# A change to a kernel

A Trainium2 kernel in raw Bass. Each change is traced through the code before it is run; then its result is given, and at the end why.

## The inputs

From the reference program:

~~~python
D_MODEL = 1024
BATCH = 1
SEQ = 512
DEPTH = 1
MIX_WIDTH = D_MODEL
SGU_WIDTH = MIX_WIDTH // 2
SGU_HEADS = 4
SGU_HEAD_DIM = SGU_WIDTH // SGU_HEADS
SGU_CHUNK = 128
RET_WIDTH = MIX_WIDTH - SGU_WIDTH
RET_HEADS = 4
RET_HEAD_DIM = RET_WIDTH // RET_HEADS
RET_CHUNK = 128
ROPE_BASE = 10000.0
IN_WIDTH = 2 * SGU_WIDTH + 4 * RET_WIDTH
IN_SPLITS = (SGU_WIDTH, 2 * SGU_WIDTH, 2 * SGU_WIDTH + RET_WIDTH,
             2 * SGU_WIDTH + 2 * RET_WIDTH, 2 * SGU_WIDTH + 3 * RET_WIDTH)
PEER_HEADS = 8
PEER_N_KEYS = 128
PEER_N_EXPERTS = PEER_N_KEYS * PEER_N_KEYS
PEER_TOPK = 16
PEER_QUERY_DIM = 256
PEER_KEY_DIM = PEER_QUERY_DIM // 2
PEER_TOKEN_BLOCK = 128
LN_EPS = 1e-5
GN_EPS = 1e-5
DEEPNORM_ALPHA = (2.0 * DEPTH) ** 0.25
DEEPNORM_BETA = (8.0 * DEPTH) ** -0.25
kernel_name = "hybrid_sgu_retention_peer_deepnorm"
_drawn_inputs = setup_inputs
def setup_inputs(seed: int = 0) -> dict:
    key = jax.random.key(seed)
    ks = jax.random.split(key, 20)
    f32 = jnp.float32
    nrm = lambda k, shape, scale: jax.random.normal(k, shape, f32) * scale
    base_decay = jnp.asarray(np.log(2.0 ** (5.0 + np.arange(RET_HEADS)) - 1.0), f32)
    return {
        "x": jax.random.normal(ks[0], (BATCH, SEQ, D_MODEL), f32),
        "w_in": nrm(ks[1], (DEPTH, D_MODEL, IN_WIDTH), D_MODEL ** -0.5),
        "sgu_ln_w": 1.0 + nrm(ks[2], (DEPTH, SGU_WIDTH), 0.02),
        "sgu_ln_b": nrm(ks[3], (DEPTH, SGU_WIDTH), 0.02),
        "sgu_w_s": nrm(ks[4], (DEPTH, SGU_HEADS, SGU_CHUNK, SGU_CHUNK), SGU_CHUNK ** -0.5),
        "sgu_b": 1.0 + nrm(ks[5], (DEPTH, SGU_HEADS, SGU_CHUNK), 0.02),
        "ret_decay_fwd": base_decay[None] + nrm(ks[6], (DEPTH, RET_HEADS), 0.05),
        "ret_decay_bwd": base_decay[None] + nrm(ks[7], (DEPTH, RET_HEADS), 0.05),
        "ret_gn_w": 1.0 + nrm(ks[8], (DEPTH, RET_WIDTH), 0.02),
        "w_out": nrm(ks[9], (DEPTH, MIX_WIDTH, D_MODEL), DEEPNORM_BETA * MIX_WIDTH ** -0.5),
        "ln1_w": 1.0 + nrm(ks[10], (DEPTH, D_MODEL), 0.02),
        "ln1_b": nrm(ks[11], (DEPTH, D_MODEL), 0.02),
        "peer_w_q": nrm(ks[12], (DEPTH, D_MODEL, PEER_HEADS * PEER_QUERY_DIM), D_MODEL ** -0.5),
        "peer_sub_keys": nrm(ks[13], (DEPTH, PEER_HEADS, 2, PEER_N_KEYS, PEER_KEY_DIM), PEER_KEY_DIM ** -0.5),
        "peer_u": nrm(ks[14], (DEPTH, PEER_N_EXPERTS, D_MODEL), D_MODEL ** -0.5),
        "peer_v": nrm(ks[15], (DEPTH, PEER_N_EXPERTS, D_MODEL), DEEPNORM_BETA),
        "ln2_w": 1.0 + nrm(ks[16], (DEPTH, D_MODEL), 0.02),
        "ln2_b": nrm(ks[17], (DEPTH, D_MODEL), 0.02),
    }
def setup_inputs(seed=0):
    import zlib
    import numpy as np
    out = dict(_drawn_inputs(seed))
    spreads = {}
    factors = {'sgu_ln_w': 3.209,
     'sgu_ln_b': 3.275,
     'sgu_b': 3.139,
     'ret_gn_w': 3.358,
     'ln2_w': 2.855,
     'ln2_b': 2.874}
    for name, (base, spread) in spreads.items():
        noise = np.random.default_rng([zlib.crc32(name.encode()), seed]).standard_normal(out[name].shape)
        drawn = base * np.exp(spread * noise) if base else spread * noise
        out[name] = __import__('jax').numpy.asarray(drawn.astype(out[name].dtype))
    for name, factor in factors.items():
        out[name] = (out[name] * factor).astype(out[name].dtype)
    return out
~~~

## The kernel

This version passes the check below. Parts that the changes do not touch are left out, as marked.

~~~python
import numpy as np
import concourse.bass as bass
from concourse import mybir
from contextlib import ExitStack
P = 128
SEQ, D = 512, 1024
NT = SEQ // P
KC = D // P
GW = 512
HEADS = 4
PH, TOPK, NK = 8, 16, 128
RING = 6
TILE0 = 4
ZSTAT_ROW = 272
GATHERED = 2
GUNITS = GATHERED * PH
DENSE = (NT - GATHERED) * P
HALF = NK // 2
DPAIRS = 4
FILL = list(range(16, HALF)) + list(range(16))
ROWS = GUNITS * TOPK
GROUPS = DENSE // 8
LAG = 2 * TOPK
EARLY = 6
EARLY_STEP = 16 * EARLY // GROUPS
LATE = HALF // 2 - EARLY
ROUND_ROW = 80
FIRST_ROWS = 3
QUARTER = HALF // 2
TEAMS = DENSE // 16
SPREAD = ((1, 0), (1, 1))
def team_rows(r, s):
    first = {(0, 1): ROUND_ROW + 1, (1, 0): ROUND_ROW + 31, (1, 1): ROUND_ROW + 61}[r, s]
    return [first + m * 15 // 8 for m in range(TEAMS)]
def teams_after(n):
    return [(r, s, m) for r, s in SPREAD for m, row in enumerate(team_rows(r, s)) if row == n]
def products_after(n):
    return [k for k in range(HALF // 2) if n == team_rows(1, 1)[0] + (k + 2) * 15 // 8]
def sequence(r, n):
    if n < HALF:
        return n if r == 0 else HALF + n - 2 * LATE if n >= 2 * LATE else 2 * HALF + 2 * EARLY + n
    return 2 * HALF * r + n + (2 * EARLY if r == 0 else 0)
SEQUENCE = sorted((sequence(r, n), r, n) for r in range(2) for n in range(0, 2 * HALF, 2))
def chosen_before(n):
    units = []
    if n % TOPK == 2 and n // TOPK + 2 < GUNITS:
        units.append(n // TOPK + 2)
    if n >= 8 and (n - 8) % 3 == 0 and (n - 8) // 3 < DENSE // P * PH:
        units.append(GUNITS + (n - 8) // 3)
    return units
BATCH = 4
WIDE = 4
PAIRS = WIDE * TOPK + (TOPK - WIDE) * WIDE
HEAD_ORDER = list(range(TILE0, PH)) + list(range(TILE0))
ALPHA = 2.0 ** 0.25
EPS = 1e-5
SCALE = float(P) ** -0.5
STRIP = 2 * SEQ - P
NEG = -3.0e38
PIECES = 2
GATE_SCALE = 2.0 ** 14
GV, GU, GQ, GK, GRV, GG = range(6)
GROUP_COL = {GV: 512, GU: 0, GQ: 1024, GK: 1536, GRV: 2048, GG: 2560}
WRING = 4
WPART = 4
def static_jobs():
    jobs = []
    def add(kind, *arg, by):
        jobs.append((kind, arg, by))
    def split(g, *parts):
        for c in parts:
            jobs.append(("split", (g, c), None))
    def transposed(t):
        add("xT", t, 0, by="dve")
        add("xT", t, 1, by="dve")
    transposed(0)
    split(GV, 0)
    transposed(1)
    split(GV, 1, 2, 3)
    for t in range(NT):
        add("gv", t, by="act")
        if t + 2 < NT:
            transposed(t + 2)
        if t in (1, 2):
            split(GU, 2 * (t - 1), 2 * (t - 1) + 1)
    add("wsT", by="act")
    for q in range(4):
        add("keysT", q, by="dve")
    for c in range(4):
        add("gu", c, by="act")
        if c < 2:
            split(GQ, 2 * c, 2 * c + 1)
    for h in range(HEADS):
        add("mix", h, by="dve")
    for i in range(2 * NT):
        w, t = divmod(i, NT)
        add("qk", w, t, by="dve")
        if i:
            add("qkT", *divmod(i - 1, NT), by="act")
        if t in (1, 2):
            split(GK + w, 2 * t - 2, 2 * t - 1)
    for t in range(NT):
        add("rv", t, by="act")
        if t == 0:
            add("qkT", 1, NT - 1, by="act")
        if t < 2:
            split(GG, 2 * t, 2 * t + 1)
    def score(h):
        for m in range(NT):
            add("score", h, m, by="dve")
    score(0)
    add("rg", 0, by="act")
    score(1)
    add("rg", 1, by="act")
    add("read", 0, by="dve")
    add("rg", 2, by="act")
    add("rg", 3, by="act")
    score(2)
    add("read", 1, by="dve")
    score(3)
    jobs.append(("norm", (1,), None))
    add("read", 2, by="dve")
    add("read", 3, by="dve")
    jobs.append(("norm", (3,), None))
    add("outA", 0, 0, by="dve")
    add("outA", 0, 1, by="dve")
    for h in range(HEADS):
        add("rT", h, by="act")
    front = len(jobs)
    for kind, *arg in (("out", 0, 0), ("out", 0, 1), ("outA", 1, 0), ("hT", 0, 0), ("hT", 0, 1),
                       ("query0", 0), ("keys0", 0), ("query0", 1), ("keys0", 1), ("outA", 1, 1),
                       ("out", 1, 0), ("out", 1, 1), ("out", 2, 0), ("out", 2, 1), ("query0", 2), ("keys0", 2),
                       ("out", 3, 0), ("out", 3, 1), ("query0", 3), ("keys0", 3),
                       ("hT", 1, 0), ("hT", 1, 1), ("hT", 2, 0), ("hT", 2, 1), ("hT", 3, 0), ("hT", 3, 1)):
        add(kind, *arg, by="dve" if kind in ("out", "outA") else "act")
    for t in range(GATHERED):
        jobs.append(("scale", (t,), None))
    for n in range(PH):
        add("query", n, 0, by="act")
        if n:
            add("keys", n - 1, 0, by="act")
        add("query", n, 1, by="act")
        if n:
            add("keys", n - 1, 1, by="act")
    add("keys", PH - 1, 0, by="act")
    add("keys", PH - 1, 1, by="act")
    during = {(0, 2): 0, (0, 9): 1, (0, 20): 2, (0, 28): 3, (1, 5): 8, (1, 12): 9, (1, 21): 10}
    def dense_first_half(r):
        for n in range(LATE if r == 1 else HALF // 2):
            if r == 1 and n < TEAMS:
                add("team", 1, 1, n, by="act")
                if n + 1 < TEAMS:
                    jobs.append(("onehot", (1, n + 1), None))
            add("act", r, n, by="act" if r == 0 else "dve")
            if (r, n) in during:
                jobs.append(("gelu", (during[r, n],), None))
            if (r, n) == (0, 24):
                jobs.append(("gates", (), None))
            if (r, n) == (0, 29):
                add("selT", 0, by="act")
                add("selT", 1, by="act")
    def gate_round():
        waiting = []
        for n in range(GROUPS):
            jobs.append(("half", (n,), None))
            while waiting and waiting[0] <= EARLY_STEP * (n - 1):
                add("act", 1, LATE + waiting.pop(0) // 16 - 1, by="dve")
            add("gate", n, by="dve")
            jobs.append(("early", (n,), None))
            if EARLY_STEP * (n + 1) // 16 > EARLY_STEP * n // 16:
                waiting.append(EARLY_STEP * (n + 1) // 16 * 16)
        for done in waiting:
            add("act", 1, LATE + done // 16 - 1, by="dve")
    def dense_second_half(r, units):
        for u in units:
            jobs.append(("gelu", (u,), None))
        if r == 0:
            jobs.append(("onehot", (0, 0), None))
        for n in range(HALF):
            if r == 0 and n >= QUARTER + 1 and (n - QUARTER) % 2:
                m = (n - QUARTER) // 2
                add("team", 1, 0, m, by="act")
                jobs.append(("onehot", divmod(m + 1, TEAMS), None))
                if m in between:
                    jobs.append(("gelu", (between[m],), None))
            jobs.append(("expert", (r, n), None))
    between = {1: 6, 9: 7}
    dense_first_half(0)
    gate_round()
    dense_second_half(0, range(4, 6))
    dense_first_half(1)
    dense_second_half(1, range(11, GUNITS))
    placed, used, n_front, n_score, n_late = [], [0] * 8, 0, 0, 0
    scoring = late = False
    for i, (kind, arg, by) in enumerate(jobs):
        if kind in ("split", "norm", "scale", "gelu", "gates", "expert", "onehot", "half", "early"):
            placed.append((kind, arg, by, None, None))
            continue
        if kind == "out" and arg[0] < 2:
            b, n = next((b, n) for k, a, _, b, n in placed if k == "outA" and a == arg)
            placed.append((kind, arg, by, b, n))
            continue
        scoring = scoring or kind == "score"
        b = n_front % 8
        n_front += 1
        late = late or kind == "outA"
        if kind == "outA":
            b = 2 * arg[0] + arg[1]
        elif kind == "read":
            b = 4 + arg[0]
        elif kind == "gate":
            b = 4 + arg[0] % 2
        elif kind == "act" and arg[0] == 1 and arg[1] >= LATE:
            b = 6 + arg[1] % 2
        elif scoring and not late:
            b = n_score % 4
            n_score += 1
        elif late:
            b = 4 + n_late % 4
            n_late += 1
        placed.append((kind, arg, by, b, used[b]))
        used[b] += 1
    return placed, used, front
def layer(nc, x, w_in, sgu_ln_w, sgu_ln_b, sgu_w_s, sgu_b, decay_fwd, decay_bwd, gn_w, w_out, ln1_w, ln1_b,
          w_q, sub_keys, peer_u, peer_v, ln2_w, ln2_b, rope, u_pairs, v_pairs, out):
    f32, i32 = mybir.dt.float32, mybir.dt.int32
    u32 = mybir.dt.uint32
    f32r = mybir.dt.float32r
    bf16 = mybir.dt.bfloat16
    f16 = mybir.dt.float16
    ALU, ACT = mybir.AluOpType, mybir.ActivationFunctionType
    AX = mybir.AxisListType
    JOBS, USED, FRONT = static_jobs()
    BANK = {(kind,) + arg: (b, n) for kind, arg, _, b, n in JOBS}
    TEAM = [("team",) + rs + (m,) for rs in SPREAD for m in range(TEAMS)]
    TEAM0 = {rs: k * TEAMS for k, rs in enumerate(SPREAD)}
    ctx = ExitStack()
    with ctx:
        def sb(name, shape, dt=f32):
            return ctx.enter_context(nc.sbuf_tensor(name, shape, dt))
        def sem(name):
            return ctx.enter_context(nc.semaphore(name))
        def parts(name, shape):
            with nc.sbuf_tensor(name, shape, f32r) as view:
                return view
        wparts = parts("weight_parts", [P, WRING * KC * GW])[:, :].rearrange("p (s k n) -> p s k n", s=WRING, k=KC)
        big = sb("big", [P, 16 * D])
        wring = big[:, :].rearrange("p (s k n) -> p s k n", s=WRING, k=KC)
        rows = big[:, :].rearrange("p (s n) -> p s n", n=D)
        urow = [rows[:, s, :] for s in range(RING)]
        vrow = [rows[:, 8 + s, :] for s in range(RING)]
        xlo = parts("x_lo", [P, NT * D])[:, :].rearrange("p (t k n) -> p t k n", t=NT, k=KC)
        xh = sb("xh", [P, NT * D])
        spare_acts = sb("spare_acts", [P, 1024])
        xhi = parts("x_hi", [P, KC * SEQ])[:, :].rearrange("p (k n) -> p k n", k=KC)
        xT = sb("xT", [P, KC, SEQ])
        def w_lo(g):
            return wparts[:, 2 * (g % 2), :, :]
        def w_hi(g):
            return wparts[:, 2 * (g % 2) + 1, :, :]
        def w_full(g):
            return wring[:, 2 * (g % 2), :, :]
        prob1 = big[:, 0:2048].rearrange("p (m n) -> p m n", m=NT)
        rnorm = big[:, 2048:4096].rearrange("p (h n) -> p h n", h=HEADS)
        y = sb("y", [P, NT * D])
        strip = y[:, 0:HEADS * STRIP].rearrange("p (h n) -> p h n", h=HEADS)
        pool_mem = sb("pool_mem", [P, 20480])
        S = pool_mem[:, 0:8192]
        mix1 = pool_mem[:, 8192:12288]
        qk1 = pool_mem[:, 12288:16384]
        lnp = pool_mem[:, 16384:18432].rearrange("p (a n) -> p a n", a=2)
        keysT = pool_mem[:, 18432:20480].rearrange("p (q n) -> p q n", q=2 * PH)
        X = pool_mem[:, 4096:20480].rearrange("p (i n) -> p i n", i=HALF)
        lnp2 = S[:, 0:2048].rearrange("p (a n) -> p a n", a=2)
        S4 = S.rearrange("p (t q n) -> p t q n", t=NT, q=2 * PH)
        rv = S[:, 0:2048].rearrange("p (t n) -> p t n", t=NT)
        gate = S[:, 2048:4096].rearrange("p (t n) -> p t n", t=NT)
        keys_raw = S[:, 2048:4096].rearrange("p (q n) -> p q n", q=2 * PH)
        gains = S[:, 4096:6144].rearrange("p (g n) -> p g n", g=4)
        prob0 = S[:, 6144:8192].rearrange("p (m n) -> p m n", m=NT)
        ws_raw = S[:, 6144:6656].rearrange("p (h n) -> p h n", h=HEADS)
        tmp = S[:, 6144:8192].rearrange("p (m n) -> p m n", m=NT)
        prob = [prob0, prob1]
        mixT = mix1.rearrange("p (k n) -> p k n", k=KC)
        vln = mixT[:, 4:8, :]
        ahead, behind = (mix1[:, 2048 + 1024 * i:2048 + 1024 * i + STRIP] for i in range(2))
        acc_rows = [y[:, t * D:(t + 1) * D] for t in range(GATHERED)]
        qh0 = y[:, 2 * D:2 * D + 512].rearrange("p (s q n) -> p s q n", s=2, q=2)
        qh = mix1[:, D:3 * D].rearrange("p (s q n) -> p s q n", s=2, q=2)
        qkT = qk1.rearrange("p (a h n) -> p a h n", a=2, h=HEADS)
        wq = qk1.rearrange("p (s k n) -> p s k n", s=2, k=KC)
        wr = sb("wr", [P, 1024])
        wsT = wr[:, 0:512].rearrange("p (h n) -> p h n", h=HEADS)
        ropet = wr[:, 512:1024].rearrange("p (t a n) -> p t a n", t=NT, a=2)
        xT1 = xT[:, :, :].rearrange("p k n -> p (k n)")
        hT = xT1.rearrange("p (a k n) -> p a k n", a=2, k=KC)
        dring = [y[:, 2048:4096], big[:, 6 * D:8 * D], big[:, 14 * D:16 * D], xT1[:, 0:2048]]
        ohj = wr[:, :].bitcast(f16).rearrange("p (b q n t) -> p b q n t", b=2, q=2, t=4)
        lookd = wr[:, :].bitcast(bf16)
        ohi = sb("ohi", [P, 2, 2, PIECES, HALF, 4], f16)
        grid = sb("grid", [P, NK, 4], f16)
        table = sb("table", [P, TOPK, TOPK], bf16)
        work = sb("work", [P, 512])
        lookg = work[:, 0:256].bitcast(bf16)
        ohi16 = ohi[:].rearrange("p b q c n t -> p b (q c n t)").rearrange(
            "p b (q c n t) -> p b q c n t", q=4, c=PIECES, t=4)
        alpha_ident = ohi[:].rearrange("p b q c n t -> p (b q c n t)")[:, 0:2 * P].bitcast(f32)
        eq16 = work[:, 0:256].bitcast(f16).rearrange("p (q n t) -> p q n t", q=4, t=4)
        eqi = [work[:, 256 * k:256 * k + 256].bitcast(f16).rearrange("p (q n t) -> p q n t", q=2, t=4)
               for k in range(2)]
        ident = sb("ident", [P, P])
        zstat = sb("zstat", [P, 5, 2])
        zsum, zmean, zvar, zscale, zshift = (zstat[:, k, :] for k in range(5))
        zsq = [pool_mem[:, 4096 + a * D:4096 + (a + 1) * D] for a in range(2)]
        iota = sb("iota", [P, NK])
        dec = sb("dec", [P, 10, 2 * HEADS])
        st = sb("st", [P, 8, 6])
        mv = sb("mv", [P, 8, 2])
        nw = sb("nw", [P, 4, 8])
        top = sb("top", [P, 2, TOPK])
        topi = sb("topi", [P, BATCH + 1, 2, TOPK], u32)
        pos = sb("pos", [P, BATCH + 1, TOPK], u32)
        posab = sb("posab", [P, BATCH, 2, TOPK], u32)
        topb = sb("topb", [P, BATCH, 2, TOPK, 4], bf16)
        posb = sb("posb", [P, BATCH, 2, TOPK], bf16)
        pick = sb("pick", [P, 2, TOPK])
        best = sb("best", [P, GUNITS, TOPK])
        idx = sb("idx", [P, GUNITS, TOPK], i32)
        negmax = sb("negmax", [P, GUNITS])
        esum = sb("esum", [P, GUNITS])
        rsum = sb("rsum", [P, GUNITS])
        dots = sb("dots", [P, 4, TOPK])
        wgt = sb("wgt", [P, 2, TOPK])
        sel = sb("sel", [P, 2, 2, PH, TOPK])
        ohl = sel[:].rearrange("p a b h k -> p (a b h k)").bitcast(f16).rearrange("p (q n t) -> p q n t", q=2, t=4)
        gated = sb("gated", [P, 2 * PH, TOPK])
        minus_key = gated[:].rearrange("p u k -> p (u k)")
        dsum = sb("dsum", [P, 2 * PH])
        selT = sb("selT", [P, 2, DENSE], f16)
        pieces = sb("pieces", [P, DENSE // 4, PIECES, 4], f16)
        gateT = [work[:, 256:512], work[:, 0:256]]
        early_acts = [xh[:, GATHERED * D + 512 * k:GATHERED * D + 512 * k + 512] for k in range(4)] + [
            spare_acts[:, 512 * k:512 * k + 512] for k in range(EARLY - 4)]
        ps = ctx.enter_context(nc.psum_tensor("ps", [P, 8, 512], f32))
        acc = [ps[:, 2 * k:2 * k + 2, :].rearrange("p a n -> p (a n)") for k in range(2)]
        full = [sem(f"bank_full{b}") for b in range(8)]
        free = [sem(f"bank_free{b}") for b in range(8)]
        s_x = [sem(f"x_loaded{t}") for t in range(NT)]
        s_w = [[sem(f"weights_loaded{s}_{c}") for c in range(WPART)] for s in range(2)]
        s_whi, s_gvlo, s_wlo = sem("weights_hi_ready"), sem("weights_gv_lo_ready"), sem("weights_lo_ready")
        s_wo = [sem(f"w_out_loaded{s}") for s in range(2)]
        s_wdone = sem("weights_used")
        s_ws, s_keys, s_rope = sem("ws_loaded"), sem("keys_loaded"), sem("rope_loaded")
        s_gain, s_dec, s_ln = sem("gains_loaded"), sem("decay_loaded"), sem("ln_loaded")
        s_const = sem("constants_ready")
        s_xhi, s_xT = sem("xT_hi_ready"), sem("xT_ready")
        s_wsT, s_keysT = sem("wsT_ready"), sem("keysT_ready")
# ... lines 358 to 395 left out
        def w_low(engine, g, c):
            ks = slice(c * KC // WPART, (c + 1) * KC // WPART)
            return engine.tensor_tensor(w_lo(g)[:, ks, :], w_full(g)[:, ks, :], w_hi(g)[:, ks, :].bitcast(f32),
                                        ALU.subtract)
        block = ctx.enter_context(nc.Block())
        @block.sync
        def _(sp):
            def load_group(g, parts=range(WPART)):
                if g >= 2:
                    sp.wait_ge(s_wdone, g - 1)
                c0, n = GROUP_COL[g], KC // WPART
                for c in parts:
                    sp.dma_start(w_full(g)[:, c * n:(c + 1) * n, :], w_in3[:, c * n:(c + 1) * n, c0:c0 + GW]
                                 ).then_inc(s_w[g % 2][c], 16)
            def load_x(t):
                sp.dma_start(xh[:, t * D:(t + 1) * D], x[0, t * P:(t + 1) * P, :]).then_inc(s_x[t], 16)
# ... lines 412 to 442 left out
            def load_pair(p):
# ... lines 444 to 448 left out
                elif p == 3:
                    sp.wait_ge(s_wqd, TILE0 + PH)
                elif p >= DPAIRS:
                    _, r0, n0 = SEQUENCE[p - DPAIRS]
                    if n0 >= HALF:
                        sp.wait_ge(s_vblkd, r0 * HALF + n0 - HALF + 2)
                    else:
                        bank, used_ = BANK["act", r0, n0 // 2]
                        sp.wait_ge(full[bank], used_ + 1)
                if n < HALF:
                    src = u_pairs[(r * HALF + (FILL[n] if r == 0 else n)) // 2]
                else:
                    src = v_pairs[(r * HALF + n - HALF) // 2]
                sp.dma_start(dring[p % DPAIRS], src).then_inc(s_blk[p % DPAIRS], 16)
            for p in range(HALF + EARLY):
                load_pair(p)
            sp.wait_ge(s_best, PH)
            sp.dma_start(lnp2[:, 0, :], ln2_w[0].partition_broadcast(P)).then_inc(s_ln, 16)
            sp.dma_start(lnp2[:, 1, :], ln2_b[0].partition_broadcast(P)).then_inc(s_ln, 16)
# ... lines 468 to 501 left out
            def gather_u(n):
                u, e = divmod(n, TOPK)
                if e == 0:
                    pool.wait_ge(s_idx, u + 1)
                if n >= RING:
                    pool.wait_ge(s_dot, n - RING + 1)
                nc.gpsimd.indirect_dma_start(urow[n % RING], None, peer_u2,
                                             bass.IndirectOffsetOnAxis(ap=idx[:, u, e:e + 1], axis=0)
                                             ).then_inc(s_u[n % RING], 16)
            def gather_v(n):
                u, e = divmod(n, TOPK)
                if n == 0:
                    pool.wait_ge(s_wdone, 8)
                if n >= RING:
                    pool.wait_ge(s_vadd, n - RING + 1)
                nc.gpsimd.indirect_dma_start(vrow[n % RING], None, peer_v2,
                                             bass.IndirectOffsetOnAxis(ap=idx[:, u, e:e + 1], axis=0)
                                             ).then_inc(s_v[n % RING], 16)
# ... lines 520 to 525 left out
        def _(act):
            A = nc.scalar
            def copy(dst, src):
                return A.activation(dst, src, ACT.Copy)
            def exps(u):
                act.wait_ge(s_best, u + 1)
                A.activation(best[:, u, :], best[:, u, :], ACT.Exp, bias=negmax[:, u:u + 1],
                             accum_out=esum[:, u:u + 1]).then_inc(s_exp, 1)
# ... lines 534 to 536 left out
            for kind, arg, by, b, n in JOBS:
# ... lines 538 to 556 left out
                if kind == "onehot":
# ... lines 558 to 564 left out
                    continue
                if kind == "gelu":
                    u = arg[0]
                    exps(u)
# ... lines 569 to 575 left out
                if kind == "split":
# ... lines 577 to 580 left out
                    continue
                if by != "act" and kind not in ("xT", "act"):
                    continue
                act.wait_ge(full[b], n + 1)
# ... lines 585 to 630 left out
                elif kind == "query":
                    n_, p = arg
                    t0 = 0 if HEAD_ORDER[n_] >= TILE0 else 1
                    copy(qh[:, n_ % 2, p, t0 * P:], bank[:, t0 * P:]).then_inc(free[b], 1)
                    A.drain().then_inc(s_qh, 1)
                elif kind == "keys":
                    n_, p = arg
                    h = HEAD_ORDER[n_]
                    t0 = 0 if h >= TILE0 else 1
                    copy(S4[:, t0:, 2 * h + p, :], bank4[:, t0:, :]).then_inc(free[b], 1)
                    A.drain().then_inc(s_sc, 1)
                elif kind == "act" and arg[0] == 0:
                    n_ = arg[1]
                    i = FILL[2 * n_]
                    if i == 0:
                        act.wait_ge(s_chosen, 2 * PH)
                    if i == 48:
                        act.wait_ge(s_h, 2 * NT)
# ... lines 649 to 695 left out
        def _(dve):
            V = nc.vector
            fence = V.drain
            def rstd(var, n, post=None):
# ... lines 700 to 711 left out
                for _ in range(3):
                    fence()
                    if n == 1:
                        V.scalar_tensor_tensor(a, r, neg_half, r, ALU.mult, ALU.mult)
                    else:
                        V.tensor_tensor(a, r, r, ALU.mult)
                        fence()
# ... lines 719 to 723 left out
            def layer_norm(z, w, b, done=None, known=0):
# ... lines 725 to 731 left out
                for i in range(n):
# ... lines 733 to 735 left out
                    last = V.scalar_tensor_tensor(z[:, c], z[:, c], r, b[:, c], ALU.mult, ALU.add)
                    if done is not None and i < n - 1:
                        last.then_inc(done, 1)
                return last
# ... lines 740 to 861 left out
            def residual(t, half):
                b, n = BANK["out", t, half]
                if half == 0:
                    dve.wait_ge(s_x[t], 32)
                dve.wait_ge(full[b], n + 1)
                z = xh[:, t * D + half * 512:t * D + half * 512 + 512]
                V.scalar_tensor_tensor(z, z, ALPHA, ps[:, b, :], ALU.mult, ALU.add).then_inc(free[b], 1)
            def first_norm(t, known=0):
                fence()
                layer_norm(xh[:, t * D:(t + 1) * D], lnp[:, 0, :], lnp[:, 1, :], s_h, known).then_inc(s_h, 1)
            def top16(src, values, index, spare):
                V.max(values[:, 0:8], src)
                fence()
                V.max_index(index[:, 0:8], values[:, 0:8], src)
                V.match_replace(spare, values[:, 0:8], src, NEG)
                fence()
                V.max(values[:, 8:16], spare)
                fence()
                V.max_index(index[:, 8:16], values[:, 8:16], spare)
            def choose(scores, values, slot, pruned):
                cand = work[:, 0:PAIRS if pruned else 256]
                spare = work[:, 256:512]
                for p in range(2):
                    top16(scores[:, p, :], top[:, p, :], topi[:, slot, p, :], spare[:, p * NK:(p + 1) * NK])
                fence()
                for a0, a1, width in ((0, WIDE, TOPK), (WIDE, TOPK, WIDE)) if pruned else ((0, TOPK, TOPK),):
                    c = a0 * TOPK
                    a = top[:, 0, a0:a1].unsqueeze(2).broadcast_to([P, a1 - a0, width])
# ... lines 890 to 892 left out
                fence()
                top16(cand, values, pos[:, slot, :], spare[:, 0:cand.shape[-1]])
                fence()
            def positions():
                p = posb[:, 0, :, :]
                V.tensor_scalar(posab[:, 0, 0, :], pos[:, BATCH, :], 4, None, ALU.logical_shift_right)
                V.tensor_scalar(posab[:, 0, 1, :], pos[:, BATCH, :], 15, None, ALU.bitwise_and)
                fence()
                V.tensor_copy(p, posab[:, 0])
# ... lines 902 to 935 left out
            def choose_gathered(u):
                t, h = divmod(u, PH)
                if t == 0 and h < TILE0:
                    dve.wait_ge(s_sc0, h + 1)
                elif t == 0:
                    dve.wait_ge(s_sc, 2 * (h - TILE0) + 2)
                else:
                    dve.wait_ge(s_sc, 2 * PH)
                choose(S4[:, t, 2 * h:2 * h + 2, :], best[:, u, :], BATCH, False)
                positions()
# ... lines 946 to 949 left out
            def choose_dense(n):
                i, a = divmod(n, 2)
                h = HEAD_ORDER[i]
                dve.wait_ge(s_sc, 2 * i + 2)
                choose(S4[:, GATHERED + a, 2 * h:2 * h + 2, :], gated[:, a * PH + h, :], n % BATCH, True)
                fence().then_inc(s_chosen, 1)
                if n % BATCH == BATCH - 1:
                    pruned_positions()
                    look_up(slice(0, BATCH), lookd,
                            lambda s: sel[:, s % 2, :, HEAD_ORDER[(n - BATCH + 1 + s) // 2], :])
            def dense_offsets():
                V.tensor_copy(dsum[:], gated[:, :, 0])
                fence()
                V.tensor_tensor(gated[:], gated[:], dsum[:].unsqueeze(2).broadcast_to([P, 2 * PH, TOPK]),
                                ALU.subtract).then_inc(s_off, 1)
            def dense_gates():
                dve.wait_ge(s_dexp, 1)
                V.tensor_reduce(dsum[:], gated[:], AX.X, ALU.add)
                fence()
                V.tensor_scalar(dsum[:], dsum[:], 1.0 / GATE_SCALE, None, ALU.mult)
                fence()
                V.reciprocal(dsum[:], dsum[:])
                fence()
                V.tensor_tensor(gated[:], gated[:], dsum[:].unsqueeze(2).broadcast_to([P, 2 * PH, TOPK]),
                                ALU.mult).then_inc(s_gates, 1)
            def product_row(n):
                u, e = divmod(n, TOPK)
                dve.wait_ge(s_u[n % RING], 16 * (1 + n // RING))
                V.tensor_tensor_reduce(out=urow[n % RING], in0=urow[n % RING],
                                       in1=xh[:, u // PH * D:(u // PH + 1) * D], scale=1.0, scalar=0.0,
                                       op0=ALU.mult, op1=ALU.add, accum_out=dots[:, u % 4, e:e + 1]).then_inc(s_dot, 1)
            def weights(u):
                dve.wait_ge(s_exp, u + 1)
                V.reciprocal(rsum[:, u:u + 1], esum[:, u:u + 1])
                fence()
                dve.wait_ge(s_gel, u + 1)
                V.scalar_tensor_tensor(wgt[:, u % 2, :], dots[:, u % 4, :], rsum[:, u:u + 1], best[:, u, :],
                                       ALU.mult, ALU.mult)
                fence()
            def add_row(n):
                u, e = divmod(n, TOPK)
                t = u // PH
                if n == 0:
                    dve.wait_ge(s_y, GATHERED)
                if e == 0:
                    weights(u)
                dve.wait_ge(s_v[n % RING], 16 * (1 + n // RING))
                V.scalar_tensor_tensor(acc_rows[t], vrow[n % RING], wgt[:, u % 2, e:e + 1], acc_rows[t],
                                       ALU.mult, ALU.add).then_inc(s_vadd, 1)
                fence()
            def both(part, width):
                return part.unsqueeze(1).broadcast_to([P, 2, width, 4])
            def spread(row, n, width):
                return selT[:, row, 8 * n:8 * n + 8].rearrange("p (q t) -> p q t", q=2).unsqueeze(2).broadcast_to(
                    [P, 2, width, 4])
            def first_key(n):
                V.tensor_tensor(eqi[n % 2], spread(0, n, HALF), both(grid[:, 0:HALF, :], HALF), ALU.is_equal)
            def gate_rows(n):
                if n + 1 < GROUPS:
                    first_key(n + 1)
                V.tensor_tensor(ohj[:, n % 2, 0:1], spread(1, n, NK)[:, 0:1], both(grid[:], NK)[:, 0:1], ALU.is_equal)
                V.tensor_tensor(ohi[:, n % 2].rearrange("p q c n t -> p q c (n t)"),
                                eqi[n % 2].rearrange("p q n t -> p q (n t)").unsqueeze(2).broadcast_to(
                                    [P, 2, PIECES, HALF * 4]),
                                pieces[:, 2 * n:2 * n + 2].rearrange("p q c t -> p (q c) t").unsqueeze(2).broadcast_to(
                                    [P, 2 * PIECES, HALF, 4]), ALU.mult)
                fence().then_inc(s_oh, 1)
# ... lines 1017 to 1033 left out
            def gate_pieces():
                for c in range(PIECES):
                    piece = pieces[:, :, c, :]
                    whole, rest = (gateT[k % 2].rearrange("p (g t) -> p g t", t=4) for k in (c, c + 1))
                    V.tensor_copy(piece, whole)
                    if c < PIECES - 1:
                        fence()
                        V.tensor_tensor(rest, whole, piece, ALU.subtract)
                    fence()
            def dense_weights(n):
                b, used_ = BANK["gate", n]
                dve.wait_ge(full[b], used_ + 1)
                if n == 0:
                    dve.wait_ge(s_act, 1)
                x3 = X[:, :, 8 * n:8 * n + 8]
                V.scalar_tensor_tensor(x3, ps[:, b, :].rearrange("p (t i) -> p i t", t=8), 1.0 / GATE_SCALE, x3,
                                       ALU.mult, ALU.mult).then_inc(free[b], 1)
            def gated_gelu(n):
                b, _ = BANK["act", 1, n]
                if n % TEAMS == 0:
                    dve.wait_ge(s_gx, n // TEAMS + 1)
                x3 = X[:, 2 * n:2 * n + 2, :]
                if n >= LATE:
                    dve.wait_ge(s_early, n - LATE + 1)
                    V.tensor_tensor(x3, early_acts[n - LATE].rearrange("p (i n) -> p i n", i=2), x3, ALU.mult
                                    ).then_inc(s_earlyd, 1)
                    return
                dve.wait_ge(s_gl, n + 1)
                V.tensor_tensor(x3, ps[:, b, :].rearrange("p (i n) -> p i n", i=2), x3, ALU.mult).then_inc(free[b], 1)
            def dense_scale():
                dve.wait_ge(s_zvar, 1)
                V.tensor_scalar(zvar[:], zvar[:], 1.0 / D, None, ALU.mult)
                r = rstd(zvar[:], 2)
                V.tensor_copy(zscale[:], r)
                V.tensor_tensor(zshift[:], zmean[:], r, ALU.mult)
                fence().then_inc(s_zstat, 1)
            def dense_outputs():
                for k in range(4):
                    dve.wait_ge(s_zn, k + 1)
                    z = xh[:, (2 * GATHERED + k) * 512:(2 * GATHERED + k + 1) * 512]
                    c = slice(k % 2 * 512, (k % 2 + 1) * 512)
                    V.tensor_tensor(z, z, lnp2[:, 0, c], ALU.mult)
                    fence()
                    V.tensor_tensor(z, z, lnp2[:, 1, c], ALU.add).then_inc(s_zout, 1)
            def finish(z):
                return layer_norm(z, lnp2[:, 0, :], lnp2[:, 1, :], s_ln2)
# ... lines 1080 to 1100 left out
            for n in range(ROWS + LAG):
                for c in chosen_before(n) if n < ROWS else ():
                    if c < GUNITS:
                        choose_gathered(c)
                    else:
                        choose_dense(c - GUNITS)
                if n == 54:
                    dense_offsets()
                if n == 67:
                    dense_gates()
                if n == ROUND_ROW:
                    dve.wait_ge(s_selT, 2)
                    gate_pieces()
# ... lines 1114 to 1129 left out
                if n == ZSTAT_ROW:
                    dense_scale()
                if n == PH * TOPK + LAG:
                    dve.wait_ge(s_ln, 64)
                    finish(acc_rows[0]).then_inc(s_ln2, 1)
# ... lines 1135 to 1138 left out
        def _(pe):
            T = nc.tensor
            def product(dst, lhs, rhs, n):
                for i in range(n):
                    last = T.matmul(dst, lhs(i), rhs(i), start=(i == 0), stop=(i == n - 1))
                return last
            def project(dst, g, first, x_of, w_of, x_left=True):
                xs, ws = (lambda k: x_of(xhi4, k), lambda k: x_of(xlo, k)), (w_hi(g), w_lo(g))
                for n, (xp, wp) in enumerate(((0, 0), (1, 0), (0, 1))):
                    for k in range(KC):
                        if first and k % (KC // WPART) == 0 and n != 1:
# ... lines 1150 to 1152 left out
                            elif g == GV:
                                pe.wait_ge(s_gvlo, c + 1)
                            else:
                                pe.wait_ge(s_wlo, WPART * (g - 1) + c + 1)
                        a, b_ = xs[xp](k), w_of(ws[wp], k)
                        last = T.matmul(dst, *((a, b_) if x_left else (b_, a)),
                                        start=(n == 0 and k == 0), stop=(n == 2 and k == KC - 1))
                return last
            def project_tokens(dst, g, t):
                return project(dst, g, t == 0, lambda x_, k: x_[:, t, k, :], lambda w_, k: w_[:, k, :])
            def group(half):
                pe.wait_ge(s_wo[half], 16)
                return wring[:, 2 + half, :, :]
            xhi4 = xhi.rearrange("p k (t n) -> p t k n", t=NT)
            def block_of(r, n):
                pair, side = divmod(sequence(r, n), 2)
                pe.wait_ge(s_blk[pair % DPAIRS], 16 * (1 + pair // DPAIRS))
                return dring[pair % DPAIRS][:, side * D:(side + 1) * D]
            pe.wait_ge(s_const, 3)
            for kind, arg, by, b, n in JOBS:
                if kind in ("split", "norm", "scale", "gelu", "gates", "onehot", "half"):
                    continue
                if kind == "early":
                    for m in range(EARLY_STEP * arg[0], EARLY_STEP * (arg[0] + 1)):
# ... lines 1177 to 1180 left out
                        cols = block_of(1, 2 * n_ + q).rearrange("p (k n) -> p k n", k=KC)
                        last = T.matmul(ps[:, b, q * DENSE:(q + 1) * DENSE], cols[:, k, :], hT[:, 1, k, :],
                                        start=(k == 0), stop=(k == KC - 1))
                        if q == 1 and k == KC - 1:
# ... lines 1185 to 1188 left out
                if kind == "expert":
# ... lines 1190 to 1204 left out
                    continue
                if n and not (kind == "out" and arg[0] < 2):
                    pe.wait_ge(free[b], n)
                bank = ps[:, b, :]
# ... lines 1209 to 1253 left out
                elif kind in ("rv", "rg"):
                    t = arg[0]
                    last = project_tokens(bank, GRV if kind == "rv" else GG, t)
                    used = t == NT - 1
                elif kind == "score":
# ... lines 1259 to 1316 left out
                elif kind == "query":
                    i_, p = arg
                    n_ = TILE0 + i_
                    t0 = 0 if HEAD_ORDER[i_] >= TILE0 else 1
                    if p == 0:
                        pe.wait_ge(s_wq[n_ % 2], 16 * (n_ // 2 + 1))
# ... lines 1323 to 1328 left out
                elif kind == "keys":
                    i_, p = arg
                    h = HEAD_ORDER[i_]
                    pe.wait_ge(s_qh, 2 * i_ + p + 1)
                    for t in range(0 if h >= TILE0 else 1, NT):
                        last = T.matmul(bank4[:, t, :], qh[:, i_ % 2, p, t * P:(t + 1) * P],
                                        keysT[:, 2 * h + p, :], start=True, stop=True)
                elif kind == "act":
                    r, n_ = arg
                    for q in range(2):
                        cols = block_of(r, 2 * n_ + q).rearrange("p (k n) -> p k n", k=KC)
                        last = product(bank[:, q * DENSE:(q + 1) * DENSE], lambda k: cols[:, k, :],
                                       lambda k: hT[:, 1, k, :], KC)
                elif kind == "selT":
# ... lines 1343 to 1351 left out
                    T.transpose(bank4[:, 1, :], sel[:, a, 1].rearrange("p h k -> p (h k)"), ident[:])
                    last = T.transpose(bank4[:, 2, :], gated[:, a * PH:(a + 1) * PH, :].rearrange("p h k -> p (h k)"),
                                       ident[:])
                elif kind == "gate":
# ... lines 1356 to 1364 left out
                elif kind == "team":
                    r, s, m = arg
                    g = TEAM0[r, s] + m
                    for t in range(16):
                        hot = ohj[:, g % 2] if t < 8 else ohl
                        if t == 0:
                            pe.wait_ge(s_oh, GROUPS + g + 1)
# ... lines 1372 to 1387 left out
_INS = ["x", "w_in", "sgu_ln_w", "sgu_ln_b", "sgu_w_s", "sgu_b", "ret_decay_fwd", "ret_decay_bwd", "ret_gn_w",
        "w_out", "ln1_w", "ln1_b", "peer_w_q", "peer_sub_keys", "peer_u", "peer_v", "ln2_w", "ln2_b"]
def kernel(**inputs):
# ... lines 1391 to 1396 left out
    for name in _INS:
        a = _np.ascontiguousarray(inputs[name])
        arrays[f"in_{name}_dram"] = a
        args.append(nc.dram_tensor(f"in_{name}_dram", a.shape, _mybir.dt.from_np(a.dtype), kind="ExternalInput").ap())
# ... lines 1401 to 1406 left out
    args.append(nc.dram_tensor("rope_dram", table.shape, _mybir.dt.float32, kind="ExternalInput").ap())
    blocks = _np.ascontiguousarray(inputs["peer_u"][0].reshape(NK, NK, KC, P).transpose(0, 3, 2, 1))
    pairs = (blocks, inputs["peer_v"][0].reshape(NK, NK, D))
    for name, table in zip(("u_pairs_dram", "v_pairs_dram"), pairs):
        table = _np.ascontiguousarray(table.reshape(HALF, 2, P, D).transpose(0, 2, 1, 3).reshape(HALF, P, 2 * D))
        arrays[name] = table
        args.append(nc.dram_tensor(name, table.shape, _mybir.dt.float32, kind="ExternalInput").ap())
    out = nc.dram_tensor("out_dram", (1, SEQ, D), _mybir.dt.float32, kind="ExternalOutput").ap()
# ... lines 1415 to 1418 left out
~~~

## The check

Each version is built for the chip and then run in the instruction-level simulator with its race detector on. The run must end, and the outputs must be finite and agree with the reference within bounds. A version can fail by a data race, a semaphore race, a deadlock, NaN or inf, wrong values, a read of memory that it has not written, or a refusal by the build. The simulator fills memory that was never written with NaN and refuses most reads of bytes that still belong to an earlier tile.

## Change 1, to the kernel above

~~~diff
--- before.py
+++ after.py
@@ -24,8 +24,10 @@
 EARLY = 6
 EARLY_STEP = 16 * EARLY // GROUPS
 LATE = HALF // 2 - EARLY
-ROUND_ROW = 80
+ROUND_ROW = 84
 FIRST_ROWS = 3
+CHOICES_ROW = 24
+EARLY_CHOICES = {ROUND_ROW + 4: 8, ROUND_ROW + 10: 9, ROUND_ROW + 17: 10, ROUND_ROW + 24: 11, ROUND_ROW + 94: 12}
 QUARTER = HALF // 2
 TEAMS = DENSE // 16
 SPREAD = ((1, 0), (1, 1))
@@ -42,11 +44,11 @@
     return 2 * HALF * r + n + (2 * EARLY if r == 0 else 0)
 SEQUENCE = sorted((sequence(r, n), r, n) for r in range(2) for n in range(0, 2 * HALF, 2))
 def chosen_before(n):
-    units = []
-    if n % TOPK == 2 and n // TOPK + 2 < GUNITS:
+    units = [EARLY_CHOICES[n]] if n in EARLY_CHOICES else []
+    if n % TOPK == 2 and n // TOPK + 2 < GUNITS and n // TOPK + 2 not in EARLY_CHOICES.values():
         units.append(n // TOPK + 2)
-    if n >= 8 and (n - 8) % 3 == 0 and (n - 8) // 3 < DENSE // P * PH:
-        units.append(GUNITS + (n - 8) // 3)
+    if n >= CHOICES_ROW and (n - CHOICES_ROW) % 2 == 0 and (n - CHOICES_ROW) // 2 < DENSE // P * PH:
+        units.append(GUNITS + (n - CHOICES_ROW) // 2)
     return units
 BATCH = 4
 WIDE = 4
@@ -136,6 +138,8 @@
     for t in range(GATHERED):
         jobs.append(("scale", (t,), None))
     for n in range(PH):
+        if n == 4:
+            jobs.append(("gelu", (0,), None))
         add("query", n, 0, by="act")
         if n:
             add("keys", n - 1, 0, by="act")
@@ -144,7 +148,7 @@
             add("keys", n - 1, 1, by="act")
     add("keys", PH - 1, 0, by="act")
     add("keys", PH - 1, 1, by="act")
-    during = {(0, 2): 0, (0, 9): 1, (0, 20): 2, (0, 28): 3, (1, 5): 8, (1, 12): 9, (1, 21): 10}
+    during = {(0, 2): 1, (0, 12): 2, (0, 26): 3, (1, 5): 8, (1, 12): 9, (1, 21): 10}
     def dense_first_half(r):
         for n in range(LATE if r == 1 else HALF // 2):
             if r == 1 and n < TEAMS:
@@ -154,7 +158,7 @@
             add("act", r, n, by="act" if r == 0 else "dve")
             if (r, n) in during:
                 jobs.append(("gelu", (during[r, n],), None))
-            if (r, n) == (0, 24):
+            if (r, n) == (0, 21):
                 jobs.append(("gates", (), None))
             if (r, n) == (0, 29):
                 add("selT", 0, by="act")
~~~

### Trace

1. The diff, hunk by hunk.
 - `ROUND_ROW` goes from 80 to 84. It moves `gate_pieces`, the `s_selT` wait, the `team_rows` and `products_after` by four rows.
 - `CHOICES_ROW = 24` and `EARLY_CHOICES = {88: 8, 94: 9, 101: 10, 108: 11, 178: 12}` are new.
 - `chosen_before` changes. Dense choices run at rows 24, 26, ..., 54 instead of 8, 11, ..., 53. Gathered units 8 to 12 follow the dictionary. Touched: `work`, `top`, `topi`, `pos`, `S4`, `gated`, `best`, `idx`, `s_best`, `s_idx`, `s_chosen`.
 - `gelu(0)` moves to before query 4 in the ACT order.
 - `during` moves gelu 1, 2 and 3 to act (0,2), (0,12) and (0,26). Touched: `best`, `negmax`, `esum`, `dots`, `s_best`, `s_exp`, `s_dot`, `s_gel`.
 - `gates` moves from act (0,24) to act (0,21). Touched: `gated`, `s_off`, `s_dexp`.

2. Does `gelu(0)` ahead of query 4 close a cycle? It needs unit 0's dots, so DVE must finish row 15. Rows 0 to 15 hold one choice, unit 2 at row 2, which waits `s_sc0` >= 3; those keys0 jobs come before every query. The first `choose_dense`, waiting `s_sc` >= 2, is now at row 24. The gathers wait `s_idx` 1 and `s_dot`, and `weights(0)` is first needed at row 32. No printed wait of rows 0 to 15 needs query 4, so this closes.

3. Dense choices against `dense_offsets`. The last is (54-24)//2 = 15 at row 54. In the loop the `chosen_before(n)` calls precede `if n == 54: dense_offsets()`. Each choice ends in `fence().then_inc(s_chosen, 1)`, and unit 15 (15 % 4 == 3) also runs its `look_up` there. All sixteen rows of `gated` are therefore written before they are read. ACT's overwrite of tile 2 and 3 scores through X begins at `i == 0`, act (0,24), and waits `s_chosen` 16. That closes as well.

4. `gates` after act (0,21): its exp needs the offsets of row 54, and `dense_gates` waits `s_dexp` at row 67. Up to row 54 DVE needs gelu 0 and 1 (`weights(1)` at row 48), both earlier in the ACT order. `gelu(2)` after (0,12) needs row 47 and serves row 64. `gelu(3)` after (0,26) needs row 63 and serves row 80. There is no cycle.

5. Gathered units by row: 2 at 2, 3 at 18, 4 at 34, 5 at 50, 6 at 66, 7 at 82, 8 at 88, 9 at 94, 10 at 101, 11 at 108, 12 and 13 at 178, 14 at 194, 15 at 210. The order still ascends, so counted waits on `s_best` and `s_idx` keep their meaning. Unit 12's first product is row 192, after its choice at 178. `gather_u(192)` also waits `s_dot` 187, so this choice is early enough. The `lnp2` load over S[0:2048] waits `s_best` 8, after unit 7 has read tile 0.

6. Late gelus against the shifted teams. Team (1,0,m) is at 115 + m*15//8; m = 1 gives 116 and m = 9 gives 131, ahead of the needs of gelu 6 (row 128) and gelu 7 (row 144). Team (1,1,5) is at 145 + 9 = 154, ahead of 160 for gelu 8. Team (1,1,12) is at 167, ahead of 176. Act (1,21) reuses the bank of act (1,17), whose product is at 145 + 35 = 180, ahead of 192. These orders hold.

7. Who owns `work` around the round? `choose` writes `cand = work[:, 0:256]` for an unpruned choice, and `spare = work[:, 256:512]`. `gateT = [work[:, 256:512], work[:, 0:256]]` lies on the same bytes. At `ROUND_ROW` DVE does `dve.wait_ge(s_selT, 2)` and then `gate_pieces()`, whose first operation is `V.tensor_copy(piece, whole)` with `whole` from `gateT[0]`. Nothing on DVE fills `gateT[0]` between that wait and that copy. The data comes from job `selT` (by="act"): PE transposes `sel` and `gated` into a bank, and ACT evacuates it. So ACT writes work[256:512] ahead of `s_selT` reaching 2. The exact ACT line is left out, but the consumer and the wait fix the producer.

8. When may ACT write it? The transpose reads finished gates, so it follows `s_gates`, incremented in `dense_gates` at row 67. The window is row 67 to the `s_selT` wait. Before the change the window was rows 67 to 80, with unit 6 at row 66 and unit 7 at row 82: no choice fell inside it. Now it is rows 67 to 84. Row 82: 82 % 16 == 2, 82//16 + 2 = 7, and 7 is not among `EARLY_CHOICES.values()` = 8 to 12. So `choose_gathered(7)` runs at row 82, inside the window.

9. Does a wait close this? Unit 7 has t = 0, h = 7, so the wait is `s_sc` >= 2*(7-4)+2 = 8, long met. `weights(3)` at row 80 waits `s_gel` 4, which covers ACT through the gelu after (0,26); the `selT` jobs come after (0,29). Product and add rows 80 to 82 wait only for gathers. In the other direction, ACT cannot be waiting for unit 7 before `selT`: in the passing version unit 7 came after the `s_selT` wait, so such a wait would have been a cycle. Neither order is enforced. The Trainium skill's architecture page says engines run in parallel and synchronize only through semaphores, with unsynchronized access to one memory a hazard.

10. Consequence. `top16` writes match_replace results into `spare[:, p*NK:(p+1)*NK]`, which is work[256:512], and reads them back. ACT's `gateT[0]` copy hits the same bytes. If ACT is first, the candidates destroy the gates before `gate_pieces` at row 84. If DVE is first, the accesses are still unordered, and a race detector working from semaphores sees that.

11. Do units 8 to 11, at rows 88 to 108, strike `eqi`, which `first_key(n + 1)` fills one group ahead? Rows of the gate groups sit in left-out lines, so this stays undecided. The fault of step 8 precedes them in any case.

12. Weighing. The orders of the choices, gelus, gates and teams hold. The fault met first is the unordered pair on work[256:512] between ACT's `selT` evacuation and `choose_gathered(7)` on DVE, present on every schedule because no semaphore links them. Damaged gate values would be its secondary form. The forecast is a data race.

Verdict before the run: it fails with a data race (chance of passing: 7 in 100).

### Result

The version produced NaN or inf.

~~~text
NonfiniteError: pieces has 1024 nonfinite elements, 3.125%
~~~

## Trying a fix

Steps 8 to 10 found this. The last `match_replace` of unit 7 leaves eight `NEG` per partition in work[256:512]; as f16 they overflow: 8 × 128 = 1024, and 3.125% of `piece`'s 32768 elements. Unit 7 must precede `s_gates`.

~~~diff
--- before.py
+++ after.py
@@ -28,5 +28,5 @@
 FIRST_ROWS = 3
 CHOICES_ROW = 24
-EARLY_CHOICES = {ROUND_ROW + 4: 8, ROUND_ROW + 10: 9, ROUND_ROW + 17: 10, ROUND_ROW + 24: 11, ROUND_ROW + 94: 12}
+EARLY_CHOICES = {67: 7, ROUND_ROW + 4: 8, ROUND_ROW + 10: 9, ROUND_ROW + 17: 10, ROUND_ROW + 24: 11, ROUND_ROW + 94: 12}
 QUARTER = HALF // 2
 TEAMS = DENSE // 16
~~~

At row 67 the loop makes its choices before `dense_gates()`, so unit 7 is done with `work` before `s_gates` lets the transposes and ACT's copy run. Units stay ascending, `s_sc` 8 is met by jobs ahead of every dense gelu, and `s_best` 8 only comes earlier. The remaining risk is step 11: units 8 to 11 may strike `eqi`, whose row schedule is left out. A pass is the likelier outcome. Chance of passing: 74 in 100.

The patched version passed the check.

The run confirms that unit 7 at row 67 clears the nonfinite values, and that units 8 to 11 at rows 88 to 108 pass; the patched version was not run on a chip. That `s_gates` opens the window was a guess at left-out lines. The patch cures the fault by adding one entry to `EARLY_CHOICES`; the rest of the change stays. On this side of the round the literal 67 must come no later than the row of `dense_gates()`. The try's "Unit 7 must precede `s_gates`" is stricter than the code asks: a place after `gate_pieces`, like row 82 with `ROUND_ROW = 80`, also keeps unit 7 out of the window.

## Why change 1 failed

The deciding rule comes from the code: no choice may use `work` between the filling of `gateT[0]` and the end of `gate_pieces`. With `ROUND_ROW = 80` unit 7 came at row 82, after the pieces had been taken, and unit 6 came at row 66, before `dense_gates()`. That placing, together with `s_gates` and the `s_selT` wait, kept the two uses apart.

A chip can be harmed too, because the copy follows the choice in Vector program order: it reads either scratch or, if ACT's write lands later, gates by luck of timing.

The trace in hindsight. Steps 7 to 9 found the right bytes, row and window. The verdict was false in the form of the failure: step 12 ranked damaged gates as "its secondary form" behind a data race. The assumption left unchecked was that the race would be reported before the values were. The printed code gave the numbers: `NEG = -3.0e38`, eight replacements per `match_replace`, and an f16 tile, `pieces`, as the destination.

Step 12's "present on every schedule" holds for the missing printed wait, not for the symptom. The message names no race and does not show whether the detector would have raised one.

Step 11 left units 8 to 11 beside `eqi` undecided. The patched version keeps those rows and passes, so they are not a fault that this check finds. The orders traced in steps 2 to 6 decided nothing against the change.

To carry over. When a change moves the fill or the read of a buffer that shares bytes with scratch, or moves a user of that scratch, list every scratch user that now falls between fill and read. Then follow its sentinel values through the consumer's dtype, since -3.0e38 becomes -inf in f16.
